# A change to a kernel

A Trainium2 kernel in Tile for eight cores. Each change is traced through the code before it is run; then its result is given, and at the end why.

## The inputs

From the reference program:

~~~python
D_MODEL = 1024
BATCH = 1
SEQ = 128
DEPTH = 2
DEC_BATCH = 1
DEC_SEQ = 512
PAST_LEN = 128
GRID_W = 64
CHUNK = 64
H_A = 4
DK_A = 128
DV_A = 128
D_A = H_A * DV_A
H_B = 4
DK_B = 128
DV_B = 128
D_B = H_B * DV_B
D_MIX = D_A + D_B
D_FF = 2816
ROPE_BASE = 10000.0
EPS = 1e-6
GATE_FLOOR = 1e-12
IN_SIZES = [H_A * DK_A, H_A * DK_A, H_A * DK_A, D_A, D_A, H_B * DK_B, H_B * DK_B, D_B, D_B]
IN_OFFSETS = [int(v) for v in np.cumsum(IN_SIZES)[:-1]]
D_IN = int(sum(IN_SIZES))
kernel_name = "hybrid_hgrn2_retention_diffusion_step"
_drawn_inputs = setup_float32
def setup_float32(seed: int = 0) -> dict:
    key = jax.random.key(0)
    ks = jax.random.split(key, 20)
    nrm = lambda k, shape, s: jax.random.normal(k, shape, jnp.float32) * s
    base_logit = jnp.log(2.0 ** (5.0 + jnp.arange(H_B, dtype=jnp.float32)) - 1.0)
    return {
        "x_prompt": nrm(ks[0], (BATCH, SEQ, D_MODEL), 1.0),
        "x_sample": nrm(ks[1], (DEC_BATCH, DEC_SEQ, D_MODEL), 1.0),
        "state_hgrn": nrm(ks[2], (DEC_BATCH, DEPTH, 2, H_A, DK_A, DV_A), 0.5),
        "state_ret": nrm(ks[3], (DEC_BATCH, DEPTH, 2, H_B, DK_B, DV_B), 0.5),
        "c": nrm(ks[4], (DEC_BATCH, D_MODEL), 1.0),
        "c_ctx": nrm(ks[5], (D_MODEL,), 1.0),
        "ada_w": nrm(ks[6], (DEPTH, D_MODEL, 6 * D_MODEL), 0.5 * D_MODEL ** -0.5),
        "ada_b": nrm(ks[7], (DEPTH, 6 * D_MODEL), 0.02),
        "norm_mix": 1.0 + nrm(ks[8], (DEPTH, D_MODEL), 0.05),
        "norm_ffn": 1.0 + nrm(ks[9], (DEPTH, D_MODEL), 0.05),
        "w_in": nrm(ks[10], (DEPTH, D_MODEL, D_IN), D_MODEL ** -0.5),
        "hgrn_lb_logits": nrm(ks[11], (DEPTH, 2, H_A * DK_A), 1.0),
        "hgrn_norm": 1.0 + nrm(ks[12], (DEPTH, D_A), 0.05),
        "ret_decay_logit": base_logit[None, None, :] + nrm(ks[13], (DEPTH, 2, H_B), 0.1),
        "ret_norm": 1.0 + nrm(ks[14], (DEPTH, D_B), 0.05),
        "w_out": nrm(ks[15], (DEPTH, D_MIX, D_MODEL), D_MIX ** -0.5),
        "w_up": nrm(ks[16], (DEPTH, D_MODEL, 2 * D_FF), D_MODEL ** -0.5),
        "w_down": nrm(ks[17], (DEPTH, D_FF, D_MODEL), D_FF ** -0.5),
        "norm_final": 1.0 + nrm(ks[18], (D_MODEL,), 0.05),
    }
def setup_float32(seed=0):
    import zlib
    import numpy as np
    out = dict(_drawn_inputs(seed))
    spreads = {}
    factors = {'state_hgrn': 8.0, 'hgrn_norm': 5.598, 'ret_norm': 5.716, 'norm_ffn': 3.683}
    for name, (base, spread) in spreads.items():
        noise = np.random.default_rng([zlib.crc32(name.encode()), seed]).standard_normal(out[name].shape)
        drawn = base * np.exp(spread * noise) if base else spread * noise
        out[name] = __import__('jax').numpy.asarray(drawn.astype(out[name].dtype))
    for name, factor in factors.items():
        out[name] = (out[name] * factor).astype(out[name].dtype)
    return out
def setup_inputs():
    return {k: jnp.asarray(v).astype(jnp.bfloat16) for k, v in setup_float32(0).items()}
~~~

## The kernel

This version passes the check below. Parts that the changes do not touch are left out, as marked.

~~~python
import math
import ml_dtypes
import numpy as np
import concourse.bass as bass
import concourse.tile as tile
from concourse import mybir
F32 = mybir.dt.float32
BF = mybir.dt.bfloat16
ACT = mybir.ActivationFunctionType
ALU = mybir.AluOpType
RG = [list(range(8))]
ZMIN = math.log(1e-12)
SCALE_B = 128.0 ** -0.5
EPS = 1e-6
def input_shard_spec():
    every = ("core_a", "core_b", "hbm")
    pair = ("core_a", "core_b")
    return {
        "x_prompt": (None, every, None),
        "x_sample": (None, every, None),
        "state_hgrn": (None, None, None, pair, "hbm", None),
        "state_ret": (None, None, None, pair, "hbm", None),
# ... lines 23 to 28 left out
def _constants():
    p = np.arange(128)
    ident = np.eye(128)
    center = ident - 1.0 / 128
    perm = np.zeros((128, 128))
    perm[p, p ^ 32] = 1
    dup_i = np.concatenate([ident[:, 0:64]] * 2, axis=1)
    dup_p = np.concatenate([perm[:, 0:64]] * 2, axis=1)
    ones128 = np.full((128, 128), 1.0 / 128)
# ... lines 38 to 47 left out
    bwd.append(same & (s >= c))
    deq = 1.0 + ident
    cb = np.concatenate([ident, ones1024, center, perm, ones128, *fwd, *bwd, deq, dup_i, dup_p], axis=1)
    t = np.arange(128)[None, :]
    delta = t - p[:, None]
# ... lines 53 to 57 left out
    for half in range(2):
        where = (tok // 64) if half == 0 else (tok % 64)
        ang = where[None, :].astype(np.float32) * inv[p % 32][:, None].astype(np.float32)
        sign = np.where((p % 64) < 32, 1.0, -1.0)[:, None]
# ... lines 62 to 64 left out
def kernel(tc, ins, outs):
    nc = tc.nc
    V, S, G, T = nc.vector, nc.scalar, nc.gpsimd, nc.tensor
# ... lines 68 to 79 left out
    def after(dma, on):
        tc.add_manual_dep(
            dma.ins, on.ins.name,
            mybir.DependencyInfo(mybir.DependencyClass.Sync, mybir.DependencyReason.DATA), reason="load after exchange")
    chain = []
    def load(out, in_, on=None, small=False):
        d = nc.sync.dma_start(out=out, in_=in_)
        if on is not None:
            after(d, on)
            if small:
                return
            if len(chain) >= 4:
                after(d, chain[-4])
            chain.append(d)
    def mm(out, lhsT, rhs, start=True, stop=True):
        return T.matmul(out, lhsT, rhs, start=start, stop=stop)
# ... lines 96 to 101 left out
    ):
        def bank(name, dt=F32):
            return pp.tile([128, 512 if dt == F32 else 1024], dt, name=name, tag="ps")
        def warm(n, rhs, m=128):
            idle = bank("idle")
            for _ in range(n):
                mm(idle[0:m, 0 : rhs.shape[-1]], cb[0 : rhs.shape[0], 0:m], rhs)
        cond = cp.tile([128, 2], BF, name="cond")
        nc.scalar.dma_start(out=cond[:, 0:1], in_=ins["c"].rearrange("a p -> p a"))
        nc.scalar.dma_start(out=cond[:, 1:2], in_=ins["c_ctx"].rearrange("(p a) -> p a", a=1))
        xrow = ap.tile([80, 1024], BF, name="xrow", tag="hg")
        nc.scalar.dma_start(out=xrow[0:64, :], in_=ins["x_sample"][0])
        nc.scalar.dma_start(out=xrow[64:80, :], in_=ins["x_prompt"][0])
        ada = wp.tile([128, 2048], BF, name="ada", tag="au")
        nc.sync.dma_start(out=ada[:], in_=ins["ada_w"][0, bass.ds(offc, 128), 0:2048])
        cb = cp.tile([128, cb_np.shape[1]], BF, name="cb")
        nc.sync.dma_start(out=cb[:, 0:256], in_=cb_d[:, 0:256])
        brow = cp.tile([112, 128], BF, name="brow")
        nc.sync.dma_start(out=brow[96:112, :], in_=ins["norm_mix"].rearrange("l (a b) -> (l a) b", b=128))
        nc.sync.dma_start(out=brow[0:96, :], in_=ins["ada_b"].rearrange("l (a b) -> (l a) b", b=128))
        vrow = cp.tile([40, 128], BF, name="vrow")
        def load_vrow(on):
            r0 = 0
            for name in ("norm_ffn", "norm_final", "hgrn_norm", "ret_norm"):
                src = ins[name]
                src = src.rearrange("(a b) -> a b", b=128) if len(src.shape) == 1 else src.rearrange("l (a b) -> (l a) b", b=128)
                n = src.shape[0]
                load(vrow[r0 : r0 + n, :], src, on, True)
                r0 += n
        def load_wv(l, wv, on):
            w3 = ins["w_in"][l].rearrange("(k p) c -> p k c", p=128)
            for dst, o in ((wv[:, :, 0:128], 1536), (wv[:, :, 128:256], 3584)):
                load(dst, w3[:, :, bass.ds(off128 + o, 128)], on)
        def load_win(l, on=None):
            w3 = ins["w_in"][l].rearrange("(k p) c -> p k c", p=128)
            wq = wp.tile([128, 8, 1, 64], BF, name="wq", tag="wq")
            wz = wp.tile([128, 8, 2, 64], BF, name="wz", tag="wz")
            wb = wp.tile([128, 8, 2, 64], BF, name="wb", tag="wb")
            wv = wp.tile([128, 8, 256], BF, name="wv", tag="wv")
            for dst, o in ((wz[:, :, 0, :], 512), (wz[:, :, 1, :], 1024), (wq[:, :, 0, :], 0),
                           (wb[:, :, 0, :], 2560), (wb[:, :, 1, :], 3072)):
                load(dst, w3[:, :, bass.ds(off64 + o, 64)], on)
            if l == 1:
                load_wv(l, wv, on)
            return wq, wz, wb, wv
        def load_wg(l, on=None):
            w3 = ins["w_in"][l].rearrange("(k p) c -> p k c", p=128)
            wg = wp.tile([128, 8, 1024], BF, name="wg", tag="w16")
            for k0 in range(0, 8, 2):
                load(wg[:, k0 : k0 + 2, 0:512], w3[:, k0 : k0 + 2, 2048:2560], on)
                load(wg[:, k0 : k0 + 2, 512:1024], w3[:, k0 : k0 + 2, 4096:4608], on)
            return wg
        def load_wo(l, on=None):
            wo = wp.tile([128, 8, 1024], BF, name="wo", tag="w16")
            src = ins["w_out"][l].rearrange("(k p) c -> p k c", p=128)
            for k0 in range(8):
                load(wo[:, k0, :], src[:, k0, :], on)
            return wo
        def load_up(l, on=None):
            wu = wp.tile([128, 8, 704], BF, name="wu", tag="au")
            src = ins["w_up"][l].rearrange("(k p) c -> p k c", p=128)
            for k0 in range(0, 8, 4):
                load(wu[:, k0 : k0 + 4, 0:352], src[:, k0 : k0 + 4, bass.ds(off352, 352)], on)
                load(wu[:, k0 : k0 + 4, 352:704], src[:, k0 : k0 + 4, bass.ds(off352 + 2816, 352)], on)
            return wu
        def load_dn(l, on=None):
            wd = wp.tile([128, 3, 1024], BF, name="wd", tag="wd")
            for j in range(2):
                load(wd[:, j, :], ins["w_down"][l, 128 * j : 128 * j + 128, :], on)
            load(wd[0:96, 2, :], ins["w_down"][l, 256:352, :], on)
            return wd
        win = [None, None]
        wg, wo, wu, wd = [None, None], [None, None], [None, None], [None, None]
        cf = cp.tile([128, cf_np.shape[1]], F32, name="cf")
        rope = cp.tile([128, 2, 512], BF, name="rope")
        lgt = cp.tile([128, 4], BF, name="lgt")
        lbr = cp.tile([128, 2], BF, name="lbr")
        s0a = cp.tile([128, 2, 128], BF, name="s0a")
        s0b = cp.tile([128, 2, 128], BF, name="s0b")
        adb = []
        def loads_b(on):
# ... lines 183 to 195 left out
            for l in range(2):
                adb.append(wp.tile([128, 8, 768], BF, name="adb", tag="au"))
# ... lines 198 to 203 left out
        def loads_c(on):
            win[1] = load_win(1, on)
            wd[1] = load_dn(1, on)
            wg[1] = load_wg(1, on)
        def loads_d(on):
            wo[1] = load_wo(1, on)
            wu[1] = load_up(1, on)
        ident = cb[:, 0:128]
        ones1024 = cb[:, 128:256]
        center = cb[:, 256:384]
# ... lines 214 to 219 left out
        eps = cp.tile([128, 1], F32, name="eps")
        V.memset(eps[:], EPS)
        zeros = cp.tile([128, 1], F32, name="zeros")
        G.memset(zeros[:], 0.0)
        cz = cp.tile([128, 1], F32, name="cz")
        V.memset(cz[:], -ZMIN)
        lnsc = cp.tile([128, 1], F32, name="lnsc")
        V.memset(lnsc[:], math.log(SCALE_B))
        def silu(src, n, name):
            t = cp.tile([128, n], F32, name=f"{name}_t")
            out = cp.tile([128, n], BF, name=name)
            V.tensor_scalar_max(t[:], src, -40.0)
            S.activation(t[:], t[:], ACT.Exp, scale=-1.0)
            S.activation(t[:], t[:], ACT.Ln, bias=1.0)
            S.activation(t[:], t[:], ACT.Exp, scale=-1.0)
            V.tensor_tensor(out=out[:], in0=src, in1=t[:], op=ALU.mult)
            return out
        condb = silu(cond[:], 2, "condb")
        mod = [cp.tile([128, 48, 2], F32, name=f"mod{l}") for l in range(2)]
        def spread(name, pm, n, tag, bufs, extra=None):
            mine = cp.tile([128, n], F32, name=f"mm_{name}")
            if extra is not None:
                V.tensor_copy(mine[:, n - 2 : n], extra)
                V.tensor_copy(mine[:, 0 : n - 2], pm[:, 0 : n - 2])
            else:
                V.tensor_copy(mine[:], pm[:, 0:n])
            alls = ap.tile([128, 8, n], F32, name=f"ma_{name}", tag=tag, bufs=bufs)
            with tc.collective(replica_groups=RG, shared_outs=[alls[:]], sems=1) as cc:
                inc = cc.remote_dma_broadcast_einops(alls[:], mine[:], remote_sem=cc.sems[0], repeat="R p f -> S p R f")
                cc.wait_inc(cc.sems[0], inc, acquire=[alls[:]])
            return alls
        pma = bank("pma")
        for t in range(16):
            last = mm(pma[:, 2 * t : 2 * t + 2], ada[:, t * 128 : (t + 1) * 128], condb[:])
        alls_a = spread("a", pma, 34, "OR", 1, condb[:])
        win[0] = load_win(0, last)
        condf = cp.tile([128, 16], BF, name="condf")
        def mods_b(on):
            pmb = bank("pmb")
            i = 0
            for l in range(2):
                for t in range(6):
                    for k in range(8):
                        first = mm(pmb[:, i : i + 2], adb[l][:, k, t * 128 : (t + 1) * 128], condf[:, 2 * k : 2 * k + 2], start=(k == 0), stop=(k == 7))
                        if i == 0 and k == 0:
                            after(first, on)
                    i += 2
            return spread("b", pmb, 24, "ma_b", 1)
        px = bank("px", BF)
        for k in range(8):
            T.transpose(px[:, k * 128 : k * 128 + 80], xrow[:, k * 128 : (k + 1) * 128], ident[0:80, 0:80])
        x = cp.tile([128, 8, 80], F32, name="x")
        V.tensor_copy(x[:], px[:].rearrange("p (k t) -> p k t", t=128)[:, :, 0:80])
        pv = bank("pv", BF)
        T.transpose(pv[:, 0:112], brow[:], ident[0:112, 0:112])
        adab = cp.tile([128, 112], F32, name="adab")
        V.tensor_copy(adab[:], pv[:, 0:112])
        vec = cp.tile([128, 40], F32, name="vec")
        def setup_vec():
            pv = bank("pv", BF)
            T.transpose(pv[:, 0:40], vrow[:], ident[0:40, 0:40])
            V.tensor_copy(vec[:], pv[:, 0:40])
        nmix = [adab[:, 96:104], adab[:, 104:112]]
# ... lines 283 to 286 left out
        def make_scale(name, sc, nrm):
            out = cp.tile([128, 8, 2], F32, name=name)
            V.scalar_tensor_tensor(out=out[:], in0=sc, scalar=1.0, in1=nrm.unsqueeze(2).to_broadcast([128, 8, 2]), op0=ALU.add, op1=ALU.mult)
            return out
        tot = cp.tile([128, 32], F32, name="mt_a")
# ... lines 292 to 295 left out
        PC = ((0, 40, 0), (40, 64, 0), (64, 80, 1))
        def norm_in(src, A, pc):
            a, b, c = PC[pc]
            n = b - a
            view = lambda t: t[:, 0 : 8 * n].rearrange("p (k t) -> p k t", t=n)
            sq = tp.tile([128, 320], BF, name="sq", tag="sq")
            S.activation(view(sq), src[:, :, a:b], ACT.Square)
            t = tp.tile([128, 320], BF, name="tn", tag="tn")
            V.tensor_tensor(out=view(t), in0=src[:, :, a:b], in1=A[:, :, c : c + 1].to_broadcast([128, 8, n]), op=ALU.mult)
            return sq, t
        def norm(src, A, B, out, pc):
            norm_out(norm_in(src, A, pc), B, out, pc)
        def norm_out(pair, B, out, pc):
            a, b, c = PC[pc]
            n = b - a
            view = lambda t: t[:, 0 : 8 * n].rearrange("p (k t) -> p k t", t=n)
            sq, t = pair
            ps = bank("psn")
            for k in range(8):
                mm(ps[:, 0:n], ones1024, sq[:, k * n : k * n + n], start=(k == 0), stop=(k == 7))
            r = tp.tile([128, 40], F32, name="rs", tag="rs")
            rb = tp.tile([128, 40], BF, name="rsb", tag="rsb")
# ... lines 318 to 320 left out
            V.tensor_tensor(out=view(t), in0=view(t), in1=rbb, op=ALU.mult)
            sh = B[:, :, a:b] if B.shape[2] == 80 else B[:, :, c : c + 1].to_broadcast([128, 8, n])
            V.tensor_tensor(out=out[:, :, a:b], in0=view(t), in1=sh, op=ALU.add)
        def exchange(jobs):
            shared = [out for _, out, _ in jobs]
            with tc.collective(replica_groups=RG, shared_outs=shared, sems=len(jobs)) as cc:
                incs = [cc.remote_dma_broadcast_einops(out, src, remote_sem=cc.sems[q], **pat) for q, (src, out, pat) in enumerate(jobs)]
                for q, (_, out, _) in enumerate(jobs):
                    cc.wait_inc(cc.sems[q], incs[q], acquire=[out])
        def mixer_input():
            hg = ap.tile([128, 5120], BF, name="hg", tag="hg")
            hs = hg[:, 0:4096].rearrange("p (k t) -> p k t", k=8)
            hp = hg[:, 4096:5120].rearrange("p (k t) -> p k t", k=8)
            hv = hs.rearrange("p k (r t) -> p k r t", r=8)
            parts = [hv[:, :, :, 0:40], hv[:, :, :, 40:64], hp.rearrange("p k (r t) -> p k r t", r=8)]
            return hs, hp, hv, parts
        def gather(own, parts, i):
            return own[:, :, PC[i][0] : PC[i][1]], parts[i], dict(repeat="R p k f -> S p k R f")
        def gather_pieces(own):
            hg = ap.tile([128, 5120], BF, name="hg", tag="hg")
            views = [hg[:, 64 * a : 64 * b].rearrange("p (k t) -> p k t", k=8) for a, b, _ in PC]
            with tc.collective(replica_groups=RG, shared_outs=[hg[:]], sems=3) as cc:
                incs = [cc.remote_dma_broadcast_einops(
                    views[i].rearrange("p k (r t) -> p k r t", r=8), own[:, :, a:b],
                    remote_sem=cc.sems[i], repeat="R p k f -> S p k R f") for i, (a, b, _) in enumerate(PC)]
                for i in range(3):
                    cc.wait_inc(cc.sems[i], incs[i], acquire=[views[i]])
            return views
        h = ap.tile([128, 8, 80], BF, name="hown", tag="hown")
        for pc in range(3):
            norm(x, Am[0], mod[0][:, 0:8, :], h, pc)
        hs, hp, hv, parts = mixer_input()
        exchange([gather(h, parts, i) for i in range(3)])
        warm(6, h[:].rearrange("p k t -> p (k t)")[:, 0:512])
        G.tensor_copy(condf[:].rearrange("p (k c) -> p k c", c=2), alls_a[:, :, 32:34])
        Af, Dk, qdec = [], [], []
        kd = cp.tile([128, 4], F32, name="kd")
        g128 = cp.tile([128, 2], F32, name="g128")
        lb1 = cp.tile([128, 1], F32, name="lb1")
        nlb = cp.tile([128, 1], F32, name="nlb")
        lg = cp.tile([128, 4], F32, name="lg")
        def setup_decays():
            l1_ = cp.tile([128, 4], F32, name="lg1")
# ... lines 364 to 370 left out
            lgr = cp.tile([128, 2], F32, name="lgr")
# ... lines 372 to 374 left out
            nlgb = cp.tile([128, 4], F32, name="nlgb")
# ... lines 376 to 380 left out
            for l in range(2):
                w = cp.tile([128, 2, 128], F32, name=f"dw{l}", tag="dw", bufs=1)
# ... lines 383 to 385 left out
                e = cp.tile([128, 128], BF, name=f"de{l}", tag="de", bufs=1)
                S.activation(e[:], w[:, 0], ACT.Exp, bias=lnsc[:])
                D = cp.tile([128, 128], BF, name=f"D{l}")
                G.tensor_tensor(out=D[:], in0=e[:], in1=deq, op=ALU.mult)
                Dk.append(D)
                q_ = cp.tile([128, 128], BF, name=f"qdec{l}")
                S.activation(q_[:], cf[:, 128:256], ACT.Exp, scale=lgr[:, l : l + 1])
                qdec.append(q_)
            lbd = cp.tile([128, 1], F32, name="lbd")
# ... lines 395 to 403 left out
        def make_shift(l, j, eng, on=None):
            shb = cp.tile([128, 8, 80], BF, name=f"shb{l}{j}")
            for a, b, c in ((0, 64, 0), (64, 80, 1)):
                d = eng.tensor_copy(shb[:, :, a:b], mod[l][:, 24 * j : 24 * j + 8, c : c + 1].to_broadcast([128, 8, b - a]))
                if on is not None:
                    after(d, on)
            shift[l, j] = shb
        def setup_mods(alls):
            mod[0] = cp.tile([128, 48, 2], F32, name="mod0b")
            for l in range(2):
                V.tensor_tensor(
                    out=mod[l][:].rearrange("p (r i) c -> p r i c", i=6),
                    in0=alls[:].rearrange("p r (l i c) -> p l r i c", l=2, c=2)[:, l],
                    in1=adab[:, 48 * l : 48 * l + 48].rearrange("p (r i) -> p r i", i=6).unsqueeze(3).to_broadcast([128, 8, 6, 2]),
                    op=ALU.add)
            Am[1] = make_scale("Am1", mod[1][:, 8:16, :], nmix[1])
            Af.extend(make_scale(f"Af{l}", mod[l][:, 32:40, :], nffn[l]) for l in range(2))
            make_shift(0, 1, V)
        stp = cp.tile([128, 2, 2, 128], BF, name="stp")
        def states_out():
            sall = ap.tile([128, 8, 512], BF, name="sall", tag="big", bufs=2)
            with tc.collective(replica_groups=RG, shared_outs=[sall[:]], sems=1) as cc:
                inc = cc.remote_dma_broadcast_einops(sall[:], stp[:].rearrange("p l a v -> p (l a v)"), remote_sem=cc.sems[0], repeat="R p f -> S p R f")
                cc.wait_inc(cc.sems[0], inc, acquire=[sall[:]])
            sv = sall[:].rearrange("p (h u) (l a v) -> p h u l a v", u=2, l=2, a=2)
            for a in range(2):
                for ll in range(2):
                    for d in range(2):
                        for uu in range(2):
                            nc.sync.dma_start(out=outs[2 + a][0, ll, d, :, 64 * uu : 64 * uu + 64, :].rearrange("h i v -> i h v"),
                                              in_=sv[64 * d : 64 * d + 64, :, uu, ll, a, :])
        def sigmoid_chain(out, clamped):
            S.activation(out, clamped, ACT.Exp, scale=-1.0)
            S.activation(out, out, ACT.Ln, bias=1.0)
            S.activation(out, out, ACT.Exp, scale=-1.0)
        def out_gates(l, own, gg, half):
# ... lines 440 to 444 left out
            def run():
                gc = ap.tile([128, 320], F32, name="gc", tag="fa", bufs=7)
                V.tensor_scalar_max(gc[:], gp[:, 0:320], -40.0)
                sigmoid_chain(gc[:], gc[:])
                def fin(eng):
                    V.tensor_tensor(out=gc[:], in0=gp[:, 0:320], in1=gc[:], op=ALU.mult)
                    for i, nv in ((0, hn[l]), (1, rn[l])):
                        eng.tensor_tensor(out=gg[:, i].rearrange("p (m t) -> p m t", t=80)[:, :, cs],
                                    in0=gc[:, 160 * i : 160 * i + 160].rearrange("p (m t) -> p m t", t=40),
                                    in1=nv.unsqueeze(2).to_broadcast([128, 4, 40]), op=ALU.mult)
                return fin
            return run
        yo = [None] * 3
        def rows_tile():
            return tp.tile([128, 320], BF, name="tn", tag="tn"), tp.tile([128, 320], BF, name="sq", tag="sq")
        def rows_in(pair, pc, off):
            a, b, _ = PC[pc]
            d = slice(off, off + b - a)
            view = lambda t: t[:].rearrange("p (k t) -> p k t", t=40)[:, :, d]
            S.activation(view(pair[1]), x[:, :, a:b], ACT.Square)
            V.tensor_tensor(out=view(pair[0]), in0=x[:, :, a:b], in1=nfin.unsqueeze(2).to_broadcast([128, 8, b - a]), op=ALU.mult)
        def put_rows(pair, which):
            t, sq = pair
            ps = bank("psn")
            for k in range(8):
                mm(ps[0:40, 0:1], sq[:, k * 40 : k * 40 + 40], ones1024[:, 0:1], start=(k == 0), stop=(k == 7))
            r = tp.tile([40, 2], F32, name="rr", tag="rs")
            S.activation(r[:, 0:1], ps[0:40, 0:1], ACT.Ln, bias=eps[0:40])
            S.activation(r[:, 1:2], r[:, 0:1], ACT.Exp, scale=-0.5)
            pt = bank("pto", BF)
            for k in range(8):
                T.transpose(pt[0:40, k * 128 : k * 128 + 128], t[:, k * 40 : k * 40 + 40], ident)
            yo[which] = ap.tile([40, 1024], BF, name=f"yo{which}", tag=("EC", "MK")[which])
            V.tensor_scalar(out=yo[which][:, 0:512], in0=pt[0:40, 0:512], scalar1=r[:, 1:2], scalar2=None, op0=ALU.mult)
            S.activation(yo[which][:, 512:1024], pt[0:40, 512:1024], ACT.Copy, scale=r[:, 1:2])
        osv = outs[1][0].rearrange("(r p) c -> p r c", p=64)
        opv = outs[0][0].rearrange("(r p) c -> p r c", p=16)
        for l in range(2):
            wq, wz, wb, wv = win[l]
            gg = ap.tile([128, 2, 320], BF, name="gg", tag="gg")
            pP = bank("pP")
            mark = []
            def proj(w, i, name):
                ps = bank(name)
                for k in range(8):
                    lhsT = w[:, k].rearrange("p a b -> p (a b)")
                    mark.append(mm(ps[0 : lhsT.shape[1], :], lhsT, hs[:, k, :], start=(k == 0), stop=(k == 7)))
                for k in range(8):
                    lhsT = w[:, k].rearrange("p a b -> p (a b)")
                    mm(pP[0 : lhsT.shape[1], i * 128 : (i + 1) * 128], lhsT, hp[:, k, :], start=(k == 0), stop=(k == 7))
                return ps, pP[:, i * 128 : (i + 1) * 128]
# ... lines 496 to 501 left out
            if l == 0:
                loads_b(mark[0])
                setup_decays()
            else:
                loads_d(mark[0])
            zc = ap.tile([128, 641], F32, name="zc", tag="fa", bufs=7)
            u = ap.tile([128, 641], F32, name="u", tag="fa", bufs=7)
            l1 = ap.tile([128, 641], F32, name="l1", tag="fa", bufs=7)
            g2 = None
            if l == 1:
                g2 = ap.tile([128, 641], F32, name="g2", tag="fa", bufs=7)
            X = ap.tile([128, 641], F32, name="X", tag="fa", bufs=7)
            lo, hi = slice(0, 64), slice(64, 128)
            G.memset(zc[hi, 0:1], 1000.0)
            G.memset(zc[lo, 640:641], 0.0)
            parts = []
            def clamp(ps, c0, n):
                parts.append(V.tensor_scalar(out=zc[lo, c0 : c0 + n], in0=ps[lo, :], scalar1=-ZMIN, scalar2=0.0, op0=ALU.add, op1=ALU.max))
                parts.append(S.activation(zc[hi, c0 + 1 : c0 + 1 + n], ps[hi, :], ACT.Relu, bias=cz[hi]))
                for a in parts[:-2]:
                    for b in parts[-2:]:
                        if (parts.index(a) - parts.index(b)) % 2:
                            tc.declare_no_dep(b.ins, a.ins.name, reason="other partitions")
                tc.declare_no_dep(parts[-1].ins, parts[-2].ins.name, reason="other partitions")
            def decays(c):
                S.activation(u[:, c], zc[:, c], ACT.Exp, scale=-1.0, bias=cz[:])
                S.activation(l1[:, c], u[:, c], ACT.Ln, bias=1.0)
                if l == 1:
                    S.activation(g2[:, c], u[:, c], ACT.Ln, bias=1.0, scale=lb1[:])
                V.tensor_tensor_scan(X[:, c], zeros[:].to_broadcast([128, c.stop - c.start]) if g2 is None else g2[:, c], l1[:, c],
                                     0.0 if c.start == 0 else X[:, c.start - 1 : c.start], ALU.add, ALU.subtract)
                G.tensor_tensor(out=zc[:, c], in0=zc[:, c], in1=l1[:, c], op=ALU.add)
            clamp(zS[:, 0:320], 0, 320)
# ... lines 535 to 539 left out
            qk = ap.tile([128, 512], BF, name="qk", tag="qk")
            V.tensor_copy(qk[:], bS[:])
            r1 = ap.tile([128, 512], BF, name="r1", tag="r1")
            r2 = ap.tile([128, 512], BF, name="r2", tag="r2")
            V.tensor_tensor(out=r1[:], in0=qk[:], in1=rope[:, 0, :], op=ALU.mult)
            V.tensor_tensor(out=r2[:], in0=qk[:], in1=rope[:, 1, :], op=ALU.mult)
            pq = bank("pq")
# ... lines 547 to 552 left out
            qc = ap.tile([128, 320], F32, name="qc", tag="qc")
# ... lines 554 to 559 left out
            M4 = ap.tile([128, 160], F32, name="M4", tag="M4")
            M2 = ap.tile([128, 160], F32, name="M2", tag="M2")
            Mst = ap.tile([128, 5], F32, name="Mst", tag="Mst")
            G.memset(Mst[:, 0:1], 0.0)
            md = ap.tile([128, 3], F32, name="md", tag="md")
# ... lines 565 to 570 left out
            S1 = ap.tile([128, 640], BF, name="S1", tag="S1")
            S2 = ap.tile([128, 640], BF, name="S2", tag="S2")
            kb0, kb1 = (cz[lo], cz[hi]) if l == 0 else (nlb[lo], nlb[hi])
            S.activation(S1[lo, :], zc[lo, 0:640], ACT.Exp, scale=-1.0, bias=kb0)
            S.activation(S2[hi, :], zc[hi, 1:641], ACT.Exp, scale=-1.0, bias=kb1)
            def mids(D, hh, e1):
                nb = 640 // (2 * hh)
                v = lambda t: t.rearrange("p (b t) -> p b t", t=2 * hh)
                mid = M4[:, hh // 4 - 1 : 160 : hh // 2].unsqueeze(2).to_broadcast([128, nb, hh])
                e1.tensor_tensor(out=v(D)[:, :, 0:hh], in0=mid, in1=v(X[:, 0:640])[:, :, 0:hh], op=ALU.subtract)
                return G.tensor_tensor(out=v(D)[:, :, hh:], in0=v(X[:, 0:640])[:, :, hh:], in1=mid, op=ALU.subtract)
            order, diffs = [], {}
            for hh in (16, 8, 4):
                diffs[hh] = ap.tile([128, 640], F32, name="lvD", tag="fa", bufs=7)
# ... lines 585 to 588 left out
            pr, pr2, kt = bank("pr"), bank("pr2"), bank("kt")
            mm(pr[:], dup_i, r1[:], start=True, stop=False)
            mm(pr[:], dup_p, r2[:], start=False, stop=True)
            mm(pr2[0:64, :], ident[:, 64:128], r1[:], start=True, stop=False)
            mm(pr2[0:64, :], perm[:, 64:128], r2[:], start=False, stop=True)
            for c in range(4):
                mm(kt[:, c * 64 : c * 64 + 64], r1[:, c * 128 : c * 128 + 128], ident[:, 64:128], start=True, stop=False)
                mm(kt[:, c * 64 : c * 64 + 64], r2[:, c * 128 : c * 128 + 128], perm[:, 64:128], start=False, stop=True)
            vt = ap.tile([128, 5, 256], BF, name="vt", tag="vt")
            pvs = []
            for c2 in range(3):
                ps = bank("pv") if c2 < 2 else pP[:, 256:512]
                for c in range(2 * c2, min(2 * c2 + 2, 5)):
                    for k in range(8):
                        lhsT = hs[:, k, c * 128 : (c + 1) * 128] if c < 4 else hp[:, k, :]
                        mm(ps[:, (c % 2) * 256 : (c % 2) * 256 + 256], lhsT, wv[:, k, :], start=(k == 0), stop=(k == 7))
                pvs.append(ps)
            if l == 1:
                run0()(G)
            DG = ap.tile([128, 5, 128], BF, name="DG", tag="DG")
            F, B = slice(0, 64), slice(64, 128)
            def scaled(E, hh):
                P = tp.tile([128, 640], BF, name="lvP", tag="lvP", bufs=4)
                v = lambda t: t.rearrange("p (b t) -> p b t", t=2 * hh)
                V.tensor_tensor(out=v(P[:])[:, :, 0:hh], in0=v(S1[:])[:, :, 0:hh], in1=v(E)[:, :, 0:hh], op=ALU.mult)
                V.tensor_tensor(out=v(P[:])[:, :, hh:], in0=v(S2[:])[:, :, hh:], in1=v(E)[:, :, hh:], op=ALU.mult)
                return P
            def level(hh):
                E = tp.tile([128, 640], BF, name="lvE", tag="lvE", bufs=4)
                S.activation(E[:], diffs[hh][:], ACT.Exp)
                P = scaled(E[:], hh)
                return P
            def states(kv, keys, vcol, s0, decay, name):
                for j in range(4):
                    cf_, cb_ = (j, 3 - j) if j < 3 else (4, 4)
                    w = slice(j * 128, j * 128 + 128)
                    mm(kv[F, w], keys(0, cf_), vt[:, cf_, vcol : vcol + 128])
                    mm(kv[B, w], keys(1, cb_), vt[:, cb_, vcol : vcol + 128])
                st = ap.tile([128, 4, 128], BF, name=name, tag=name)
                rv = ap.tile([128, 3, 128], BF, name=f"{name}r", tag="rv")
# ... lines 629 to 638 left out
            def mix(o, st, q, vcol, att):
                for i in range(4):
                    w = slice(i * 128, i * 128 + 128)
                    mm(o[:, w], st[:, i, :], q[:, w], start=True, stop=False)
                    mm(o[:, w], vt[:, i, vcol : vcol + 128], att(i), start=False, stop=True)
            QBp = ap.tile([64, 128], BF, name="QBp", tag="QBp")
            KBp = ap.tile([64, 128], BF, name="KBp", tag="KBp")
            S.copy(QBp[:], bP[0:64, :])
            S.copy(KBp[:], bP[64:128, :])
            QB = ap.tile([128, 512], BF, name="QB", tag="QB")
            KB = ap.tile([64, 512], BF, name="KB", tag="KB")
            mm(kt[:, 256:320], KBp[:], ident[0:64, 0:64])
            mm(kt[:, 320:448], KBp[:], QBp[:])
            S.copy(QB[:], pr[:])
            S.copy(KB[:], pr2[0:64, :])
            KTB = ap.tile([128, 2, 320], BF, name="KTB", tag="KTB")
            for d in range(2):
                S.activation(KTB[:, d, :], kt[:, 0:320], ACT.Copy, scale=kd[:, 2 * l + d : 2 * l + d + 1])
            QBd = ap.tile([128, 512], BF, name="QBd", tag="QBd")
            V.tensor_tensor(out=QBd[:].rearrange("p (c t) -> p c t", t=128), in0=QB[:].rearrange("p (c t) -> p c t", t=128),
                            in1=qdec[l][:].unsqueeze(1).to_broadcast([128, 4, 128]), op=ALU.mult)
            ABp = ap.tile([128, 128], BF, name="ABp", tag="ABp")
            V.tensor_tensor(out=ABp[:], in0=kt[:, 320:448], in1=Dk[l][:], op=ALU.mult)
            f1, b1 = bank("f1"), bank("b1")
            for li, hh in enumerate((16, 8, 4)):
                P = level(hh)
# ... lines 665 to 670 left out
            D = ap.tile([128, 640], F32, name="lvD", tag="fa", bufs=7)
            E1 = tp.tile([128, 640], BF, name="lvE", tag="lvE", bufs=4)
            E2 = tp.tile([128, 640], BF, name="lvE", tag="lvE", bufs=4)
            P1 = tp.tile([128, 640], BF, name="lvP", tag="lvP", bufs=4)
            P2 = tp.tile([128, 640], BF, name="lvP", tag="lvP", bufs=4)
# ... lines 676 to 681 left out
            for c in range(5):
                for g in range(4):
                    o = c * 128 + g * 32
                    mm(f2[g * 32 : g * 32 + 32, c * 32 : c * 32 + 32], P1[F, o : o + 32], P2[F, o : o + 32])
                    mm(b2[g * 32 : g * 32 + 32, c * 32 : c * 32 + 32], P2[B, o : o + 32], P1[B, o : o + 32])
            v5 = lambda t: t[:, 0:640].rearrange("p (c t) -> p c t", t=128)
            DC = ap.tile([128, 2, 640], F32, name="DC", tag="big", bufs=2)
            DE, DS = DC[:, 0], DC[:, 1]
            ce = G.tensor_tensor(out=v5(DE), in0=M4[:, 31:160:32].unsqueeze(2).to_broadcast([128, 5, 128]), in1=v5(X), op=ALU.subtract)
            after(ce, order[-1])
            cs_ = G.tensor_tensor(out=v5(DS), in0=v5(X), in1=Mst[:].unsqueeze(2).to_broadcast([128, 5, 128]), op=ALU.subtract)
            after(cs_, ce)
            EC = ap.tile([128, 2, 640], BF, name="EC", tag="EC")
            S.activation(EC[:].rearrange("p a b -> p (a b)"), DC[:].rearrange("p a b -> p (a b)"), ACT.Exp)
            CE, CS = EC[:, 0], EC[:, 1]
            G.tensor_tensor(out=md[lo, :], in0=M4[lo, 31:96:32], in1=Mst[lo, 0:3], op=ALU.subtract)
            for j in range(3):
                G.tensor_tensor(out=md[hi, j : j + 1], in0=M4[hi, 127 - 32 * j : 128 - 32 * j], in1=M4[hi, 95 - 32 * j : 96 - 32 * j], op=ALU.subtract)
            dec = ap.tile([128, 3], F32, name="dec", tag="dec")
            S.activation(dec[:], md[:], ACT.Exp)
            CK = ap.tile([128, 640], BF, name="CK", tag="CK")
            CQ = ap.tile([128, 512], BF, name="CQ", tag="CQ")
            V.tensor_tensor(out=CK[F, :], in0=S1[F, :], in1=CE[F, :], op=ALU.mult)
            V.tensor_tensor(out=CK[B, :], in0=S2[B, :], in1=CS[B, :], op=ALU.mult)
            V.tensor_tensor(out=CQ[F, :], in0=S2[F, 0:512], in1=CS[F, 0:512], op=ALU.mult)
            V.tensor_tensor(out=CQ[B, :], in0=S1[B, 0:512], in1=CE[B, 0:512], op=ALU.mult)
            for c2, ps in enumerate(pvs):
                n = 2 if c2 < 2 else 1
                S.copy(vt[:, 2 * c2 : 2 * c2 + n, :].rearrange("p a b -> p (a b)"), ps[:, 0 : n * 256])
            pt = bank("pt", BF)
            for c in range(5):
                T.transpose(pt[:, c * 128 : c * 128 + 128], CK[:, c * 128 : c * 128 + 128], ident)
            KTA = ap.tile([128, 640], BF, name="KTA", tag="KTA")
            S.copy(KTA[:], pt[:, 0:640])
            kvB = bank("kvB")
            stB = states(kvB, lambda d, c: KTB[:, d, c * 64 : c * 64 + 64], 128, s0b[:, l, :], lambda j: g128[:, l : l + 1], "stB")
            S.copy(stp[:, l, 1, :], kvB[:, 384:512])
            pab = bank("pab")
            for j in range(4):
                mm(pab[:, j * 128 : j * 128 + 128], KB[:, j * 128 : j * 128 + 128], QB[0:64, j * 128 : j * 128 + 128])
            ABt = ap.tile([128, 4, 128], BF, name="ABt", tag="ABt")
            V.tensor_tensor(out=ABt[:], in0=pab[:].rearrange("p (c t) -> p c t", t=128), in1=Dk[l][:].unsqueeze(1).to_broadcast([128, 4, 128]), op=ALU.mult)
            kvA = bank("kvA")
            stA = states(kvA, lambda d, c: KTA[:, c * 128 + 64 * d : c * 128 + 64 * d + 64], 0, s0a[:, l, :], lambda j: dec[:, j : j + 1], "stA")
            S.copy(stp[:, l, 0, :], kvA[:, 384:512])
            MK = ap.tile([128, 8, 160], BF, name="MK", tag="MK")
            for dst, src, m_, i0, n in ((0, f1[:, 0:480], maskF, 0, 3), (4, b1[:, 0:480], maskB, 0, 3),
                                        (3, f2[:, 0:160], maskF, 3, 1), (7, b2[:, 0:160], maskB, 3, 1)):
                V.tensor_tensor(
                    out=MK[:, dst : dst + n, :].rearrange("p l (c t) -> p l c t", t=32),
                    in0=src.rearrange("p (l c t) -> p l c t", c=5, t=32),
                    in1=m_[:, i0 : i0 + n, :].unsqueeze(2).to_broadcast([128, n, 5, 32]),
                    op=ALU.mult,
                )
            G.tensor_tensor(out=MK[:, 0:4, :], in0=MK[:, 0:4, :], in1=MK[:, 4:8, :], op=ALU.add)
            G.tensor_tensor(out=MK[:, 0:2, :], in0=MK[:, 0:2, :], in1=MK[:, 2:4, :], op=ALU.add)
            DL = ap.tile([128, 2, 640], F32, name="DL", tag="big", bufs=2)
            first64 = mids(DL[:, 0], 64, G)
            after(first64, cs_)
            mids(DL[:, 1], 32, G)
            EL = ap.tile([128, 2, 640], BF, name="EL", tag="EC")
            S.activation(EL[:].rearrange("p a b -> p (a b)"), DL[:].rearrange("p a b -> p (a b)"), ACT.Exp)
            if l == 0:
                setup_vec()
                out_gates(l, h, gg, 0)()(V)
            run1 = out_gates(l, h, gg, 1)
            P64 = scaled(EL[:, 0], 64)
            df, db = bank("df"), bank("db")
            for c in range(5):
                o = c * 128
                mm(df[0:64, c * 64 : c * 64 + 64], P64[F, o : o + 64], P64[F, o + 64 : o + 128])
                mm(db[64:128, c * 64 : c * 64 + 64], P64[B, o + 64 : o + 128], P64[B, o : o + 64])
            S.copy(DG[0:64, :, 64:128], df[0:64, 0:320].rearrange("p (c t) -> p c t", t=64))
            S.copy(DG[64:128, :, 0:64], db[64:128, 0:320].rearrange("p (c t) -> p c t", t=64))
            P32 = scaled(EL[:, 1], 32)
            for c in range(5):
                for g in range(2):
                    o = c * 128 + g * 64
                    mm(df[g * 64 : g * 64 + 32, 320 + c * 32 : 352 + c * 32], P32[F, o : o + 32], P32[F, o + 32 : o + 64])
                    mm(db[g * 64 + 32 : g * 64 + 64, 320 + c * 32 : 352 + c * 32], P32[B, o + 32 : o + 64], P32[B, o : o + 32])
            for g in range(4):
                rows = slice(32 * g, 32 * g + 32)
                V.tensor_tensor(out=DG[rows, :, rows], in0=MK[rows, 0, :].rearrange("p (c t) -> p c t", t=32),
                                in1=MK[rows, 1, :].rearrange("p (c t) -> p c t", t=32), op=ALU.add)
            for g in range(4):
                t0 = 32 * (g ^ 1)
                eng = S.copy if g % 2 == 0 else V.tensor_copy
                eng(DG[32 * g : 32 * g + 32, :, t0 : t0 + 32], (df, db)[g % 2][32 * g : 32 * g + 32, 320:480].rearrange("p (c t) -> p c t", t=32))
            OS = ap.tile([128, 2, 8, 80], BF, name="OS", tag="ab")
            oB = bank("oB")
            mix(oB, stB, QBd, 128, lambda i: ABt[:, i, :])
            S.copy(OS[:, 1, :, 0:64], oB[:].rearrange("p (s t) -> p s t", t=64))
            oP = bank("oP")
            mm(oP[:, 128:256], vt[:, 4, 128:256], ABp[:])
            V.tensor_copy(OS[:, 1, :, 64:80], oP[:, 128:256].rearrange("p (s t) -> p s t", t=16))
            oA = bank("oA")
            mix(oA, stA, CQ, 0, lambda i: DG[:, i, :])
            S.copy(OS[:, 0, :, 0:64], oA[:].rearrange("p (s t) -> p s t", t=64))
            lastP = mm(oP[:, 0:128], vt[:, 4, 0:128], DG[:, 4, :])
            V.tensor_copy(OS[:, 0, :, 64:80], oP[:, 0:128].rearrange("p (s t) -> p s t", t=16))
            OR = ap.tile([128, 2, 8, 80], BF, name="OR", tag="OR")
            with tc.collective(replica_groups=RG, shared_outs=[OR[:]], sems=2) as cc:
                incs = {i: cc.remote_dma_broadcast_einops(OR[:, i], OS[:, i], remote_sem=cc.sems[i], rearrange="R p S f -> S p R f")
                        for i in (1, 0)}
                for i in (1, 0):
                    cc.wait_inc(cc.sems[i], incs[i], acquire=[OR[:, i]])
            if l == 0:
                alls_b = mods_b(lastP)
            run1()(V)
            if l == 0:
                setup_mods(alls_b)
            if l == 1:
                warm(5, OS[:, 0].rearrange("p s t -> p (s t)")[:, 0:512])
            on = ap.tile([128, 2, 320], BF, name="on", tag="S1")
            sums = ((1, center), (0, ident))
            ocs, sqs, pms, ogs, rls, rss = ([None, None] for _ in range(6))
            for i, st in sums:
                ocs[i] = bank("oc")
                for uu in range(2):
                    mm(ocs[i][:, 0:320], st, OR[:, i, uu:8:2, :], start=(uu == 0), stop=(uu == 1))
            for i, _ in sums:
                sqs[i] = tp.tile([128, 320], BF, name="osq", tag="sq")
                S.activation(sqs[i][:], ocs[i][:, 0:320], ACT.Square)
                pms[i] = bank("pms")
                mm(pms[i][:, 0:320], ones128, sqs[i][:])
                ogs[i] = tp.tile([128, 320], BF, name="og", tag="tn")
                V.tensor_tensor(out=ogs[i][:], in0=ocs[i][:, 0:320], in1=gg[:, i], op=ALU.mult)
            for i, _ in sums:
                rls[i] = ap.tile([128, 320], F32, name="rl", tag="fa", bufs=7)
                S.activation(rls[i][:], pms[i][:, 0:320], ACT.Ln, bias=eps[:])
            for i, _ in sums:
                rss[i] = tp.tile([128, 320], BF, name="rs2", tag="lvE", bufs=4)
                S.activation(rss[i][:], rls[i][:], ACT.Exp, scale=-0.5)
                V.tensor_tensor(out=on[:, i], in0=ogs[i][:], in1=rss[i][:], op=ALU.mult)
            osq = sqs[0]
            warm(5, osq[:])
            tg = ap.tile([128, 8, 80], F32, name="tg", tag="fa", bufs=7)
            for i in range(2):
                py = bank("py")
                for m in range(4):
                    for k in range(8):
                        mm(py[:, m * 80 : m * 80 + 80], wo[l][:, k, (4 * i + m) * 128 : (4 * i + m + 1) * 128],
                           on[:, k // 4, (k % 4) * 80 : (k % 4) * 80 + 80], start=(k == 0), stop=(k == 7))
                fs = slice(4 * i, 4 * i + 4)
                pieces = [((0, 64, 0), (64, 80, 1))] if i == 0 else [(q,) for q in PC]
                for segs in pieces:
                    for a, b, c in segs:
                        V.tensor_tensor(
                            out=tg[:, fs, a:b], in0=py[:, 0:320].rearrange("p (k t) -> p k t", t=80)[:, :, a:b],
                            in1=mod[l][:, 16 + 4 * i : 20 + 4 * i, c : c + 1].to_broadcast([128, 4, b - a]), op=ALU.mult)
                    ts = slice(segs[0][0], segs[-1][1])
                    V.tensor_tensor(out=x[:, fs, ts], in0=x[:, fs, ts], in1=tg[:, fs, ts], op=ALU.add)
            warm(8, on[:, 1])
            h2 = ap.tile([128, 8, 80], BF, name="hown", tag="hown")
            for pc in range(3):
                norm(x, Af[l], shift[l, 1], h2, pc)
            hg = gather_pieces(h2)
            warm(6, h2[:].rearrange("p k t -> p (k t)")[:, 0:512])
            if l == 1:
                states_out()
            actt = ap.tile([128, 3, 640], BF, name="actt", tag="ab")
            SB = ap.tile([128, 5120], BF, name="SB", tag="big", bufs=2)
            RB = ap.tile([128, 5120], BF, name="RB", tag="big", bufs=2)
            JS = ((0, 128), (1, 128), (2, 96))
            def up(pc):
                a, b, _ = PC[pc]
                n = 8 * (b - a)
                for j, ms in JS:
                    gS, uS = bank("gS"), bank("uS")
                    for which, dst in ((0, gS), (1, uS)):
                        o = which * 352 + j * 128
                        for k in range(8):
                            first = mm(dst[0:ms, 0:n], wu[l][:, k, o : o + ms], hg[pc][:, k, :], start=(k == 0), stop=(k == 7))
                            if l == 0 and pc == 0 and j == 0 and which == 0 and k == 0:
                                loads_c(first)
                                make_shift(1, 0, G, first)
                                make_shift(1, 1, G, first)
                    sg = ap.tile([128, 320], F32, name="sg", tag="fa", bufs=7)
                    V.tensor_scalar_max(sg[0:ms, 0:n], gS[0:ms, 0:n], -40.0)
                    sigmoid_chain(sg[0:ms, 0:n], sg[0:ms, 0:n])
                    V.tensor_tensor(out=sg[0:ms, 0:n], in0=sg[0:ms, 0:n], in1=gS[0:ms, 0:n], op=ALU.mult)
                    V.tensor_tensor(out=actt[0:ms, j, 8 * a : 8 * b], in0=sg[0:ms, 0:n], in1=uS[0:ms, 0:n], op=ALU.mult)
            def down(pc, mid=None):
                a, b, c = PC[pc]
                n = b - a
                for m in range(8):
                    if m == 4 and mid is not None:
                        mid()
                    dS = bank("dS")
                    for j, ms in JS:
                        mm(dS[:, 0 : 8 * n], wd[l][0:ms, j, m * 128 : (m + 1) * 128], actt[0:ms, j, 8 * a : 8 * b], start=(j == 0), stop=(j == 2))
                    dst = SB[:, 64 * a : 64 * b].rearrange("p (s m t) -> p s m t", s=8, m=8)[:, :, m, :]
                    src = dS[:, 0 : 8 * n].rearrange("p (s t) -> p s t", t=n)
                    gate = mod[l][:, 40 + m, c : c + 1]
                    if m % 2 == 0:
                        S.activation(dst, src, ACT.Copy, scale=gate)
                    else:
                        V.tensor_scalar(out=dst, in0=src, scalar1=gate, scalar2=None, op0=ALU.mult)
            RBp = [RB[:, 64 * a : 64 * b].rearrange("p (r f) -> p r f", r=8) for a, b, _ in PC]
            h = ap.tile([128, 8, 80], BF, name="hown", tag="hown")
            def deal(pc):
                return SB[:, 64 * PC[pc][0] : 64 * PC[pc][1]].rearrange("p (s f) -> p s f", s=8), RBp[pc], dict(rearrange="R p S f -> S p R f")
            def rows(pc):
                return yo[pc][:], yr[pc], dict(repeat="R p f -> S p R f")
            def total(pc):
                a, b, _ = PC[pc]
                n = b - a
                pf = bank("pf")
                for r in range(8):
                    last = mm(pf[:, 0 : 8 * n], ident, RBp[pc][:, r, :], start=(r == 0), stop=(r == 7))
                V.tensor_tensor(out=x[:, :, a:b], in0=x[:, :, a:b], in1=pf[:, 0 : 8 * n].rearrange("p (k t) -> p k t", t=n), op=ALU.add)
                return last
            def total_pool(pc):
                a, b, _ = PC[pc]
                for r in range(8):
                    G.tensor_tensor(out=x[:, :, a:b], in0=x[:, :, a:b], in1=RBp[pc][:, r, :].rearrange("p (k t) -> p k t", t=b - a), op=ALU.add)
            pre = [None] * 3
            def final_in(pc):
                if l == 0:
                    pre[pc] = norm_in(x, Am[1], pc)
                else:
                    if pc < 2:
                        pre[pc] = rows_tile()
                    else:
                        pre[2] = pre[1]
                    rows_in(pre[pc], pc, 24 if pc == 2 else 0)
            def final_out(pc):
                norm_out(pre[pc], shift[1, 0], h, pc)
            up(0)
            up(1)
            down(0)
            exchange([deal(0)])
            up(2)
            total_pool(0)
            down(1)
            if l == 1:
                ys = [wp.tile([128, 8, 1024], BF, name="ys", tag="w16") for _ in range(2)]
                yr = [ys[0][0:40], ys[1][0:40]]
            down(2, lambda: final_in(0))
            if l == 1:
                put_rows(pre[0], 0)
            else:
                final_out(0)
                hs, hp, hv, parts = mixer_input()
            exchange([deal(1), deal(2), rows(0) if l == 1 else gather(h, parts, 0)])
            total(1)
            total(2)
            final_in(1)
            final_in(2)
            if l == 0:
                final_out(1)
                final_out(2)
                exchange([gather(h, parts, 1), gather(h, parts, 2)])
            else:
                put_rows(pre[1], 1)
                exchange([rows(1)])
        for r in range(0, 8, 2):
            nc.sync.dma_start(out=osv[0:40, r : r + 2], in_=yr[0][:, r : r + 2])
        nc.sync.dma_start(out=osv[40:64], in_=yr[1][0:24])
        nc.sync.dma_start(out=opv, in_=yr[1][24:40])
~~~

## The check

Each version is built for the chip and then run in the instruction-level simulator with its race detector on. The run must end, and the outputs must be finite and agree with the reference within bounds. A version can fail by a data race, a semaphore race, a deadlock, NaN or inf, wrong values, a read of memory that it has not written, or a refusal by the build. The simulator fills memory that was never written with NaN and refuses most reads of bytes that still belong to an earlier tile. Tile gives a tile its slot at its first write; tiles of one tag take their slots in the order in which the code first writes them, while other ready work may be reordered; a deadlock over slots is found when the kernel is built.

## Change 1, to the kernel above

~~~diff
--- before.py
+++ after.py
@@ -883,17 +883,17 @@
                 return SB[:, 64 * PC[pc][0] : 64 * PC[pc][1]].rearrange("p (s f) -> p s f", s=8), RBp[pc], dict(rearrange="R p S f -> S p R f")
             def rows(pc):
                 return yo[pc][:], yr[pc], dict(repeat="R p f -> S p R f")
-            def total(pc):
+            def total(pc, r0=0):
                 a, b, _ = PC[pc]
                 n = b - a
                 pf = bank("pf")
-                for r in range(8):
-                    last = mm(pf[:, 0 : 8 * n], ident, RBp[pc][:, r, :], start=(r == 0), stop=(r == 7))
+                for r in range(r0, 8):
+                    last = mm(pf[:, 0 : 8 * n], ident, RBp[pc][:, r, :], start=(r == r0), stop=(r == 7))
                 V.tensor_tensor(out=x[:, :, a:b], in0=x[:, :, a:b], in1=pf[:, 0 : 8 * n].rearrange("p (k t) -> p k t", t=n), op=ALU.add)
                 return last
-            def total_pool(pc):
+            def total_pool(pc, r1):
                 a, b, _ = PC[pc]
-                for r in range(8):
+                for r in range(r1):
                     G.tensor_tensor(out=x[:, :, a:b], in0=x[:, :, a:b], in1=RBp[pc][:, r, :].rearrange("p (k t) -> p k t", t=b - a), op=ALU.add)
             pre = [None] * 3
             def final_in(pc):
@@ -912,21 +912,23 @@
             down(0)
             exchange([deal(0)])
             up(2)
-            total_pool(0)
+            total_pool(0, 3)
             down(1)
             if l == 1:
                 ys = [wp.tile([128, 8, 1024], BF, name="ys", tag="w16") for _ in range(2)]
                 yr = [ys[0][0:40], ys[1][0:40]]
-            down(2, lambda: final_in(0))
+            down(2)
+            total(0, 3)
+            final_in(0)
+            total(1)
             if l == 1:
                 put_rows(pre[0], 0)
             else:
                 final_out(0)
                 hs, hp, hv, parts = mixer_input()
             exchange([deal(1), deal(2), rows(0) if l == 1 else gather(h, parts, 0)])
-            total(1)
+            final_in(1)
             total(2)
-            final_in(1)
             final_in(2)
             if l == 0:
                 final_out(1)
~~~

### Trace

1. The diff, hunk by hunk.
 - `total(pc, r0=0)`: the loop becomes `range(r0, 8)` and the start flag `r == r0`. It touches a `pf` bank (tag "ps"), `RBp[pc]` and `x`.
 - `total_pool(pc, r1)`: the loop becomes `range(r1)`. It touches `x` and `RBp[pc]` on GpSimd.
 - `total_pool(0)` becomes `total_pool(0, 3)`.
 - `down(2, lambda: final_in(0))` becomes `down(2)`, followed by `total(0, 3)`, `final_in(0)` and `total(1)`.
 - After the second exchange, `total(1)` is gone, and `final_in(1)` moves ahead of `total(2)`.

2. Is the split sum for piece 0 complete? `total_pool(0, 3)` runs r = 0, 1, 2 and adds `RBp[0][:, 0..2, :]` into `x[:, :, 0:40]`. `total(0, 3)` runs r = 3, 4, 5, 6, 7: at r = 3 `start=(r == r0)` is true, at r = 5 both flags are false, at r = 7 `stop=(r == 7)` is true. Three terms and five terms make eight, each used once. The split is complete.

3. Does the start flag open the group properly? The first matmul has r = 3 with start set, which clears the written bits of that bank, as the Trainium skill's PSUM page states for the first matmul of a group. The output is `pf[:, 0:320]` in F32, 1280 bytes, inside one 2 KiB bank, over 128 partitions. The four later matmuls accumulate on bits the first one set. No stale sum remains.

4. Are the operands legal? The `total_pool` adds have `x` and `RB` in SBUF, so GpSimd touches no PSUM. The `tensor_tensor` in `total` has one PSUM input (`pf`) and one SBUF input (`x`), on VectorE. `ident` is 128 by 128 and `RBp[0][:, r, :]` is 128 by 320, both BF. Every operand is legal.

5. Are the two adders of piece 0 ordered? GpSimd reads and writes `x[:, :, 0:40]` three times, then VectorE in `total(0, 3)` reads and writes the same bytes. Tile records read-after-write on `x` from the tile accesses, and the code order is pool first, VectorE second, so a semaphore joins them. `final_in(0)` follows and reads `x[:, :, 0:40]` after both. Its data is finished there; the earlier form in the middle of `down(2)` is simply later now.

6. Who writes the bytes read by `total(0, 3)`? `exchange([deal(0)])` has out `RBp[0]`, and its `cc.wait_inc(cc.sems[q], incs[q], acquire=[out])` covers `RB[:, 0:2560]`. That exchange precedes both readers in the code, so piece 0 is covered.

7. Who writes the bytes read by the moved `total(1)`? `RBp` is built from `RB[:, 64 * a : 64 * b]` over `PC = ((0, 40, 0), (40, 64, 0), (64, 80, 1))`. So `RBp[1]` is `RB[:, 2560:4096]`, BF, bytes 5120 to 8192 of the partition, and r = 0 reads 192 elements there, up to r = 7 at elements 3904 to 4096. The writers of RB in the printed code are three deals: `exchange([deal(0)])` writes elements 0 to 2560, and `exchange([deal(1), deal(2), ...])` writes 2560 to 4096 and 4096 to 5120.

8. In what order do these stand? In the new text: `exchange([deal(0)])`, `up(2)`, `total_pool(0, 3)`, `down(1)`, `down(2)`, `total(0, 3)`, `final_in(0)`, `total(1)`, then `final_out(0)` and `mixer_input()` (or `put_rows`), then `exchange([deal(1), deal(2), ...])`. The read of `RBp[1]` comes before the only write of `RBp[1]`. Could Tile run the exchange first? Dependencies follow the order of accesses in the code: the read by the matmul precedes the write, which makes a write-after-read edge, so the exchange must wait for `total(1)`. The reordering allowed to ready work cannot turn that edge round.

9. What lies in those bytes at l = 0? `RB` is `[128, 5120]` BF, 10240 bytes, tag "big", bufs=2. Printed earlier tiles of the tag in layer 0 are `DC` (2 x 640 F32, 5120 bytes), `DL` (5120 bytes), then `SB` and `RB`. They take the two slots in turn, so `RB` comes into a slot whose only printed earlier holder filled bytes 0 to 5120. Bytes 5120 to 8192 of that slot have been written by no printed tile, as `sall` appears only at l = 1. Whatever the holder, `RB` itself has written only its elements 0 to 2560 when the eight matmuls of `total(1)` start reading at element 2560. The read is of never-written memory.

10. Where does it go from there? The matmul with `ident` puts the contents in `pf`, and VectorE adds `pf` to `x[:, :, 40:64]`. If the simulator merely delivers its fill, `x` becomes NaN, then `norm_out` for piece 1 and the gather carry it on. The unwritten read is met first in any case. In l = 1 the same read would find a slot already used by other tiles of the tag.

11. Does the move also lose data? After the exchange no `total(1)` is left, so partial sums arriving in `RBp[1]` are never added, and `final_in(1)` normalises the wrong `x`. That would be wrong values by itself, but later than step 9.

12. Remaining places. `total(2)` still follows the exchange that writes `RBp[2]`, and `final_in(2)` follows it, touching only tokens 64 to 80. At l = 1, `final_in(1)` before `total(2)` writes the first 24 columns of the shared rows pair and piece 2 the next 16, so they are disjoint. `down(2)` with `mid` None skips the call. No semaphore or collective is added, and the write-after-read edge in step 8 points forwards, so no cycle follows from it.

13. Weighing. The split of piece 0 holds. The certain fault is `total(1)` reading `RB[:, 2560:4096]` in layer 0 before the exchange that fills it, on every schedule. The unwritten read precedes the NaN it would spread and the missing sum. The forecast is a failure by a read of memory that was never written; NaN is the alternative face of the same fault.

Verdict before the run: it reads memory that it has not written, or goes out of bounds (chance of passing: 2 in 100).

### Result

The version read memory that it had not written, or went out of bounds.

~~~text
concourse.bass_interp.WorkerFailure: Worker process crashed during simulation: 1 (exit code 1), 2 (exit code 1), 4 (exit code 1), 5 (exit code 1), 6 (exit code 1), 7 (exit code 1), 8 (exit code 1)
Worker 1 raised RuntimeError: Attempt to read data for sbuf tensor RB_1410 (id: 167) accessed memory that's uninitialized
(The other workers' errors are in this exception's `raised`, and on stderr.)
~~~

## Trying a fix

Steps 7 to 9 found it: worker 1's refused read of `RB_1410` (id 167) is likely the hoisted `total(1)` reading `RB[:, 2560:4096]`. A repair must put `total(1)` behind the exchange with `deal(1)` and before `final_in(1)`; an earlier separate exchange would change the collectives.

~~~diff
--- before.py
+++ after.py
@@ -921,5 +921,4 @@
             total(0, 3)
             final_in(0)
-            total(1)
             if l == 1:
                 put_rows(pre[0], 0)
@@ -928,4 +927,5 @@
                 hs, hp, hv, parts = mixer_input()
             exchange([deal(1), deal(2), rows(0) if l == 1 else gather(h, parts, 0)])
+            total(1)
             final_in(1)
             total(2)
~~~

Every piece is now summed after the exchange that fills it: piece 0 as three Pool terms and five matmul terms, pieces 1 and 2 whole. The exchanges and the order of `sq` and `tn` tiles stay as in the passing version. The new risk is one more `ps` bank for `total(0, 3)` and a matmul reader of `deal(0)` beside the Pool reader. Tile orders both, so a pass is expected. Chance of passing: 88 in 100.

The patched version passed the check.

The run confirms that the patched version clears the check in the simulator; it was not run on a chip. The patch cures the fault: `total(1)` again follows the exchange with `deal(1)`. It gives up the early `total(1)`, which stood before `put_rows` or `final_out(0)`, and keeps the split of piece 0 and `final_in(1)` ahead of `total(2)`. No run tested those hunks alone, and the printed code shows no second place to mend.

## Why change 1 failed

Of the accesses to `out`, `cc.wait_inc(..., acquire=[out])` holds only this core's later reads and writes, so it cannot help a read written earlier. In change 1 `total(1)` is such a read: it is written before the exchange with `deal(1)`, the only printed writer of `RBp[1]`. Before the change, `total(1)` stood after the exchange with `deal(1)`, which protected it.

A chip would be harmed: `x[:, :, 40:64]` would receive stale bytes and lose the eight partial sums (not run).

The trace in hindsight. Steps 7 and 8 decided it and hold. The recounts hold too: 192 elements per r, 3904 to 4096 for r = 7, bytes 5120 to 8192, and five plus three terms for piece 0.

Step 9's slot history rests on the printed tiles of tag "big"; the message, which calls the memory uninitialized, agrees with it. The second fault of step 11, the partial sums never added, comes from the same misplaced call, and the patched version lacks it. The passing run agrees with steps 2 to 5 on the split of piece 0 and with step 12 on `final_in(1)` ahead of `total(2)`, in the simulator and as part of the whole version.

To carry over. When a change moves a consumer such as `total(1)` across a collective, compute the slice it reads and check that the exchange that fills that slice, with its acquire, still stands before it in the code; an earlier exchange into another slice of the same tile does not cover it.
